# A change to a kernel

A Trainium2 kernel in raw Bass. Each change is traced through the code before it is run; then its result is given, and at the end why.

## The inputs

From the reference program:

~~~python
D_MODEL = 1024
BATCH = 1
SEQ = 1024
DEPTH = 1
HEAD_DIM = 64
N_Q_HEADS = 8
N_KV_HEADS = 2
Q_PER_KV = N_Q_HEADS // N_KV_HEADS
ATTN_WIDTH = N_Q_HEADS * HEAD_DIM
KV_WIDTH = N_KV_HEADS * HEAD_DIM
WINDOW = 128
BLOCK = 128
ROPE_THETA = 500000.0
ROT_DIM = HEAD_DIM // 4
POOL_WINDOWS = (2, 4, 8, 16)
N_POOL_GROUPS = len(POOL_WINDOWS)
POOL_WIDTH = D_MODEL - ATTN_WIDTH
POOL_GROUP_WIDTH = POOL_WIDTH // N_POOL_GROUPS
MIX_WIDTH = ATTN_WIDTH + POOL_WIDTH
IN_PROJ_WIDTH = ATTN_WIDTH + 2 * KV_WIDTH + POOL_WIDTH
D_FF = 2816
FFN_RESIDUAL_WEIGHT = 0.5
LN_EPS = 1e-5
DEEPNORM_ALPHA = (2.0 * DEPTH) ** 0.25
DEEPNORM_BETA = (8.0 * DEPTH) ** -0.25
N_SUBLAYERS = 3
ADA_WIDTH = 3 * N_SUBLAYERS * D_MODEL
NEG_INF = -1e30
kernel_name = "hymba_swa_sink_multiscale_pool_macaron_deepnorm_adaln"
_drawn_inputs = setup_inputs
def setup_inputs(seed: int = 0) -> dict:
    key = jax.random.key(seed)
    ks = jax.random.split(key, 24)
    L, D = DEPTH, D_MODEL
    def nrm(k, shape, scale):
        return jax.random.normal(k, shape, jnp.float32) * scale
    v_cols = jnp.ones((IN_PROJ_WIDTH,), jnp.float32).at[
        ATTN_WIDTH + KV_WIDTH:ATTN_WIDTH + 2 * KV_WIDTH].set(DEEPNORM_BETA)
    return {
        "x": nrm(ks[0], (BATCH, SEQ, D), 1.0),
        "c": nrm(ks[1], (BATCH, D), 1.0),
        "w_ada": nrm(ks[2], (L, D, ADA_WIDTH), 0.1 * D ** -0.5),
        "b_ada": nrm(ks[3], (L, ADA_WIDTH), 0.01),
        "ffn1_w1": nrm(ks[4], (L, D, D_FF), D ** -0.5),
        "ffn1_w3": nrm(ks[5], (L, D, D_FF), D ** -0.5),
        "ffn1_w2": nrm(ks[6], (L, D_FF, D), DEEPNORM_BETA * D_FF ** -0.5),
        "ln1_g": 1.0 + nrm(ks[7], (L, D), 0.05),
        "ln1_b": nrm(ks[8], (L, D), 0.05),
        "w_in": nrm(ks[9], (L, D, IN_PROJ_WIDTH), D ** -0.5) * v_cols,
        "b_in": nrm(ks[10], (L, IN_PROJ_WIDTH), 0.01),
        "attn_sinks": nrm(ks[11], (L, N_Q_HEADS), 0.5),
        "w_pool": nrm(ks[12], (L, N_POOL_GROUPS, POOL_GROUP_WIDTH, POOL_GROUP_WIDTH), POOL_GROUP_WIDTH ** -0.5),
        "pool_scale": 1.0 + nrm(ks[13], (L, POOL_WIDTH), 0.1),
        "w_out": nrm(ks[14], (L, MIX_WIDTH, D), DEEPNORM_BETA * MIX_WIDTH ** -0.5),
        "b_out": nrm(ks[15], (L, D), 0.01),
        "ln2_g": 1.0 + nrm(ks[16], (L, D), 0.05),
        "ln2_b": nrm(ks[17], (L, D), 0.05),
        "ffn2_w1": nrm(ks[18], (L, D, D_FF), D ** -0.5),
        "ffn2_w3": nrm(ks[19], (L, D, D_FF), D ** -0.5),
        "ffn2_w2": nrm(ks[20], (L, D_FF, D), DEEPNORM_BETA * D_FF ** -0.5),
        "ln3_g": 1.0 + nrm(ks[21], (L, D), 0.05),
        "ln3_b": nrm(ks[22], (L, D), 0.05),
    }
def setup_inputs(seed=0):
    import zlib
    import numpy as np
    out = dict(_drawn_inputs(seed))
    spreads = {}
    factors = {'b_ada': 8.0, 'b_in': 21.408, 'attn_sinks': 30.059, 'b_out': 7.036}
    for name, (base, spread) in spreads.items():
        noise = np.random.default_rng([zlib.crc32(name.encode()), seed]).standard_normal(out[name].shape)
        drawn = base * np.exp(spread * noise) if base else spread * noise
        out[name] = __import__('jax').numpy.asarray(drawn.astype(out[name].dtype))
    for name, factor in factors.items():
        out[name] = (out[name] * factor).astype(out[name].dtype)
    return out
~~~

## The kernel

This version passes the check below. Parts that the changes do not touch are left out, as marked.

~~~python
import concourse.bass as bass
from concourse import mybir
from contextlib import ExitStack
P = 128
D = 1024
S = 1024
H = 512
KC = D // P
FF = 2816
ITER = FF // (2 * P)
HEAD = 64
NH = 8
WIN = (2, 4, 8, 16)
PAD = 16
ALPHA = 2.0 ** 0.25
EPS = 1e-5
# ... lines 17 to 21 left out
MIX0 = 2 * ITER
ADA_EARLY = 2
ADA_UNITS = NVEC - ADA_EARLY
V_BADA, V_LN, V_BOUT, V_BIN, V_PS = 0, 72, 120, 128, 138
NV = 142
C_A, C_B, C_AG, C_AB, C_GATE, C_N = 0, 8, 16, 24, 32, 40
# ... lines 28 to 32 left out
NZ = 10
OUT0 = 2 * NZ
OUT_DMAS = 3
def pair_dmas(n):
    if n < MIX0 or n >= PAIR0[1]:
        return 2
    m = 2 * (n - MIX0)
    if m < OUT0:
        return sum(Z_DMAS[Z_ORDER[m // NZ][m % NZ + j][0]] for j in range(2))
# ... lines 42 to 47 stand in the diff
def layer(nc, t, o_out):
    f32, f32r, u32 = mybir.dt.float32, mybir.dt.float32r, mybir.dt.uint32
    ALU, ACT, AX = mybir.AluOpType, mybir.ActivationFunctionType, mybir.AxisListType
# ... lines 51 to 60 left out
    u_hi = at("u_hi", [P, KC, S], f32r)
    u_lo = at("u_lo", [P, KC, S], f32r)
    acc = at("acc", [P, KC, S], f32)
    w_raw = [at(f"w_raw{s}", [P, 2, KC, P], f32) for s in range(2)]
    w_hi = [at(f"w_hi{s}", [P, 2, KC, P], f32r) for s in range(2)]
    w_lo = [at(f"w_lo{s}", [P, 2, KC, P], f32r) for s in range(2)]
    hid = at("hid", [P, 4, PAD + H], f32)
    scratch = at("scratch", [P, 3, D], f32)
    ident = at("ident", [P, P], f32)
    ones = at("ones", [P, P], f32)
    mean_w = at("mean_w", [P, P], f32)
    vec = at("vec", [P, NV], f32)
    mods = at("mods", [P, NVEC * KC], f32)
    coef = at("coef", [P, 4 * C_N], f32)
# ... lines 75 to 77 left out
    var_eps = small[:, 4:8]
# ... lines 79 to 110 left out
    with ctx:
        ps = ctx.enter_context(nc.psum_tensor("ps", [P, 8, H], f32))
        def sem(name):
            return ctx.enter_context(nc.semaphore(name))
# ... lines 115 to 125 left out
        ab_done, silu_ok, g_ok, gh_ok, gl_ok = (sem(n) for n in ("ab_done", "silu_ok", "g_ok", "gh_ok", "gl_ok"))
        f_done, f_used = sem("f_done"), sem("f_used")
        ada_tile = [sem("ada_tile0"), sem("ada_tile1")]
        ada_acc, ada_red = sem("ada_acc"), sem("ada_red")
        ln_sum, ln_mean, ln_cent, ln_sq, sq_used = (sem(n) for n in ("ln_sum", "ln_mean", "ln_cent", "ln_sq", "sq_used"))
        ln_var, ln_veps, ln_rstd, ln_diag, ln_bc, ln_t = (sem(n) for n in ("ln_var", "ln_veps", "ln_rstd", "ln_diag", "ln_bc", "ln_t"))
        u32_ok, uh_ok, ul_ok, acc_ok = (sem(n) for n in ("u32_ok", "uh_ok", "ul_ok", "acc_ok"))
        z_done, z_used, o_used = sem("z_done"), sem("z_used"), sem("o_used")
        sink_in, tab_in, rope_in, mask_ok, sink_ok = sem("sink_in"), sem("tab_in"), sem("rope_in"), sem("mask_ok"), sem("sink_ok")
        shuf_ok, rope_s, rope_c, rope_ok = sem("shuf_ok"), sem("rope_s"), sem("rope_c"), sem("rope_ok")
        v_t, v_ok = sem("v_t"), sem("v_ok")
        pad_ok, win_ok, diff_ok, carry_ok = sem("pad_ok"), sem("win_ok"), sem("diff_ok"), sem("carry_ok")
        pool_done, ph_ok, pl_ok = sem("pool_done"), sem("ph_ok"), sem("pl_ok")
# ... lines 139 to 145 stand in the diff
        def new_input(st, c):
            if st == 0:
                return acc[:, c, tok(1)]
            return x_u32[:, c % 2] if st == 1 else scratch[:, 1 + c % 2, 0:H]
# ... lines 150 to 152 left out
        def load_ffn_pair(sp, f, i, j):
            for a, w in enumerate((w1[f], w3[f])):
                src = w.rearrange("(k p) n -> p k n", p=P)[:, :, bass.ds(i * (2 * P) + j * P, P)]
                sp.dma_start(w_raw[j][:, a], src).then_inc(raw_in[j], 16)
        def load_w2(sp, f, i):
            src = w2[f].rearrange("(m j p) n -> m p j n", p=P, j=2)[bass.ds(i, 1)]
            sp.dma_start(w2_raw[:, :, :], src.rearrange("m p j n -> (m p) j n")).then_inc(w2_in, 16)
        def load_mix_pair(sp, n):
            for j in range(2):
                m = 2 * (n - MIX0) + j
                dst = w_raw[n % 2][:, j]
                if m < OUT0:
                    kind, c = Z_ORDER[m // NZ][m % NZ]
                    src = t["w_in"].rearrange("(k p) n -> p k n", p=P)
# ... lines 167 to 173 left out
                else:
                    col = (m - OUT0) % KC * P
                    wo = t["w_out"][:, col:col + P]
                    for a in range(2):
                        src = wo[a * 4 * HEAD:(a + 1) * 4 * HEAD].rearrange("(c d) n -> d c n", d=HEAD)
# ... lines 179 to 183 left out
        def _(sp):
# ... lines 185 to 210 left out
            for n in range(MIX0 + 2, PAIR0[1]):
                sp.wait_ge(wl_ok, n - 1)
                load_mix_pair(sp, n)
            for j in range(2):
                sp.wait_ge(wl_ok, PAIR0[1] + j - 1)
                load_ffn_pair(sp, 1, 0, j)
            sp.wait_ge(yl_ok, 16)
            sp.wait_ge(pl_ok, 8)
            load_w2(sp, 1, 0)
            with sp.Fori(0, ITER - 1) as i:
# ... lines 221 to 227 stand in the diff
                sp.wait_ge(stored[s], 16 * (2 * KC // 4))
        @block.gpsimd
        def _(pool):
            pool.memset(ident[:, :], 0.0).then_inc(small_ok, 1)
            pool.memset(ones[:, :], 1.0).then_inc(small_ok, 1)
            pool.memset(mean_w[:, :], 1.0 / D).then_inc(small_ok, 1)
# ... lines 234 to 271 left out
        def split_product(pe, out, w_h, w_l, x_h, x_l, start, stop):
            pe.matmul(out, w_h, x_h, start=start, stop=False)
            pe.matmul(out, w_h, x_l, start=False, stop=False)
# ... lines 275 to 295 stand in the diff
                    pe.wait_ge(w2l_ok, 2 * (ITER * f + i) + 2)
                for d in range(d0, d1):
                    above(pe, f_used, 2 * KC * (ITER * f + i) + KC * h + d - 1)
                    out = ps[:, 4 + d % 2]
                    for j in range(2):
                        mm = split_product(pe, out, w2_hi[:, j, d * P:(d + 1) * P], w2_lo[:, j, d * P:(d + 1) * P],
                                           g_hi[:, h, j], g_lo[:, h, j], j == 0, j == 1)
                    mm.then_inc(f_done, 1)
            def ada_reduce(i):
                pe.wait_ge(ada_acc, KC * i + KC)
                for c in range(KC):
# ... lines 307 to 313 stand in the diff
                for b in range(4):
                    mm = pe.matmul(ps[:, 7, b:b + 1], scratch[:, 0, H + b * P:H + (b + 1) * P], mean_w[:, 0:1], start=True, stop=True)
                mm.then_inc(ln_var, 1)
            def spread(s):
                pe.wait_ge(ln_diag, s + 1)
                pe.matmul(ps[:, 7], ones[:, :], scratch[:, 1, 0:H], start=True, stop=True).then_inc(ln_bc, 1)
            pe.wait_ge(const_ok, 1)
            pe.wait_ge(c_in, 16)
            pe.transpose(ps[:, 3, 0:KC], c_rows[:, :], ident[0:KC, 0:KC]).then_inc(c_tr, 1)
# ... lines 323 to 325 left out
            def x_transpose(r):
                h, c = r // KC, r % KC
                above(pe, ul_ok, r - 3)
                for b in range(4):
                    mm = pe.transpose(ps[:, 4 + r % 4, b * P:(b + 1) * P], x_nat[:, 4 * h + b, c * P:(c + 1) * P], ident[:, :])
                mm.then_inc(x_tr, 1)
            for v in (1, 0):
                pe.wait_ge(early_acc[v], KC)
                for c in range(KC):
                    mm = pe.matmul(ps[:, 3, v * KC + c:v * KC + c + 1], acc[:, v, c * P:(c + 1) * P], ones[:, 0:1], start=True, stop=True)
            mm.then_inc(mod0_ps, 1)
# ... lines 337 to 340 left out
            def ffn(f):
                if f == 0:
                    def more_x(r0, r1):
# ... lines 344 to 350 stand in the diff
                    up(0, 0, 1, 1)
                    ada_reduce(0)
# ... lines 353 to 362 stand in the diff
                def steady(i, ada):
                    up(f, i, 0, 0)
                    up(f, i, 1, 0)
                    down(f, i - 1, 1)
                    up(f, i, 0, 1)
# ... lines 368 to 374 left out
                with pe.Fori(ADA_UNITS if f == 0 else 1, ITER - 1) as i:
                    steady(i, False)
                i, s = ITER - 1, 4 * f
# ... lines 378 to 403 stand in the diff
                    mm = pe.transpose(ps[:, 4 + 2 * h, b * P:(b + 1) * P], v_tr[:, b * P:(b + 1) * P], ident[:, :])
                mm.then_inc(v_t, 1)
            def scores(n):
# ... lines 407 to 411 left out
                for c in range(4):
                    out = ps[:, 2 + c // 2, c % 2 * 2 * P:(c % 2 + 1) * 2 * P]
                    k0, out = (0, out[:, P:]) if b == 0 else ((b - 1) * P, out)
                    mm = pe.matmul(out, q_sb[rows, c, q0:q0 + P], k_sb[rows, k0:(b + 1) * P], start=True, stop=True)
                mm.then_inc(sc_done, 1)
            def transposes(n):
                pe.wait_ge(prob_ok, n + 1)
                for c in range(4):
                    mm = pe.transpose(ps[:, 4, c * P:(c + 1) * P], probs[:, c], ident[:, :])
                mm.then_inc(t_done, 1)
            def values(n):
# ... lines 423 to 426 left out
                mm = pe.matmul(ps[:, 5], v_sb[:, b], pt[:, 0], start=True, stop=(b == 0))
                if b > 0:
                    mm = pe.matmul(ps[:, 5], v_sb[:, b - 1], pt[:, 1], start=False, stop=True)
                mm.then_inc(pv_done, 1)
            def pool_mix(r):
                pe.wait_ge(diff_ok, r + 1)
                pe.wait_ge(tab_in, 32)
# ... lines 434 to 456 stand in the diff
                    v_transposes(1)
                if 1 <= s <= 8:
# ... lines 459 to 471 left out
                if s >= 1:
                    values(7 + s)
# ... lines 474 to 482 stand in the diff
                    spread(2)
            ffn(1)
# ... lines 485 to 498 stand in the diff
        @block.scalar
        def _(act):
            def w_split(n, slot, landed, used):
                if used is not None:
                    act.wait_ge(*used)
                act.wait_ge(raw_in[slot], landed)
                act.activation(w_hi[slot][:, :, :, :], w_raw[slot][:, :, :, :], ACT.Copy).then_inc(wh_ok, 1)
            def w2_split(f, i):
                above(act, f_done, 2 * KC * (ITER * f + i))
                act.wait_ge(w2_in, 16 * (ITER * f + i + 1))
                for j in range(2):
                    act.activation(w2_hi[:, j], w2_raw[:, j], ACT.Copy).then_inc(w2h_ok, 1)
            def silu(f, i, j, h):
                e = 4 * (ITER * f + i) + 2 * h + j
                act.wait_ge(ab_done, 2 * e + 1)
                act.activation(hid[:, j, 0:H], ps[:, 2 * j], ACT.Silu).then_inc(silu_ok, 1)
            def gate_hi(f, i, j, h):
                e = 4 * (ITER * f + i) + 2 * h + j
# ... lines 517 to 543 stand in the diff
                    (1, 4, t["b_in"][:, 512:IN_W], 6), (1, 10, t["pool_scale"], 4)]
            for r, row, src, n in rows:
                act.dma_start(vec_rows[r][row:row + n, :], src.rearrange("a (n p) -> (a n) p", p=P)).then_inc(vec_in, 16)
            for a in range(2):
                src = t["b_in"][:, a * 256:(a + 1) * 256].rearrange("a (c d) -> (a c) d", d=HEAD)
                act.dma_start(vec_rows[1][0:4, a * HEAD:(a + 1) * HEAD], src).then_inc(vec_in, 16)
# ... lines 550 to 553 left out
            def ffn(f):
                st, s = 4 * f, 4 * f - 1
                last = ITER - 1
                if f == 0:
# ... lines 558 to 560 left out
                    for c in range(KC):
                        input_hi(1, c)
                        if c == 3:
                            silu(0, 0, 0, 0)
# ... lines 565 to 579 stand in the diff
                        gate_hi(f, i, j, 1)
                        w_split(None, j, raw_count(PAIR0[f] + j) + 32 * (i + 1),
                                (ab_done, 8 * (ITER * f + i) + 6 + 2 * j))
# ... lines 583 to 589 left out
                with act.Fori(1, last) as i:
                    steady(i)
                for j in range(2):
# ... lines 593 to 603 stand in the diff
                    w_split(MIX0 + 1, 1, raw_count(MIX0 + 1), (ab_done, 8 * last + 8))
            ffn(0)
            def next_pair(m):
                n = MIX0 + m // 2 + 2
                w_split(n, n % 2, raw_count(n), (z_done, m + 1))
            def drain(m):
                h = m // NZ
                kind, c = Z_ORDER[h][m % NZ]
                act.wait_ge(z_done, m + 1)
# ... lines 613 to 644 left out
            def attn_hi(n):
                b, rows = n // 2, slice(n % 2 * HEAD, (n % 2 + 1) * HEAD)
                act.wait_ge(pv_done, n + 1)
                act.activation(u_hi[rows, 0:4, b * P:(b + 1) * P], ps[rows, 5].rearrange("p (c q) -> p c q", c=4), ACT.Copy).then_inc(yh_ok, 1)
            def pool_hi(r):
                h, g = r // 4, r % 4
                act.wait_ge(pool_done, r + 1)
                act.activation(u_hi[:, 4 + g, tok(h)], ps[:, 7], ACT.Copy, scale=vec[:, V_PS + g:V_PS + g + 1]).then_inc(ph_ok, 1)
            for c in range(KC):
                input_hi(2, c)
# ... lines 655 to 660 stand in the diff
            next_pair(3)
            v_store(0)
# ... lines 663 to 669 left out
                    drain(7)
                    next_pair(7)
# ... lines 672 to 677 stand in the diff
                    exps(s)
                drain(NZ + s)
# ... lines 680 to 697 left out
            squares(2)
            next_pair(OUT0 + KC + 1)
            next_pair(OUT0 + KC + 3)
            for c in range(KC):
# ... lines 702 to 714 stand in the diff
            def w_low(slot, n):
                dve.wait_ge(wh_ok, n + 1)
                dve.tensor_tensor(w_lo[slot][:, :, :, :], w_raw[slot][:, :, :, :], w_hi[slot][:, :, :, :].bitcast(f),
                                  ALU.subtract).then_inc(wl_ok, 1)
            def w2_low(f_, i):
                for j in range(2):
                    dve.wait_ge(w2h_ok, 2 * (ITER * f_ + i) + j + 1)
                    dve.tensor_tensor(w2_lo[:, j], w2_raw[:, j], w2_hi[:, j].bitcast(f), ALU.subtract).then_inc(w2l_ok, 1)
            def gated(f_, i, j, h):
                e = 4 * (ITER * f_ + i) + 2 * h + j
                dve.wait_ge(silu_ok, e + 1)
                dve.wait_ge(ab_done, 2 * e + 2)
                above(dve, gl_ok, e - 1)
# ... lines 728 to 734 stand in the diff
                    dve.wait_ge(f_done, q + 1)
# ... lines 736 to 741 stand in the diff
                    above(dve, ada_red, i)
                    dve.tensor_scalar(scratch[:, 2], scratch[:, k % 2], c_act[:, k:k + 1], None, ALU.mult).then_inc(ada_acc, 1)
                else:
                    dve.wait_ge(ada_acc, KC * i + k)
                    dve.scalar_tensor_tensor(scratch[:, 2], scratch[:, k % 2], c_act[:, k:k + 1], scratch[:, 2],
                                             ALU.mult, ALU.add).then_inc(ada_acc, 1)
# ... lines 748 to 756 left out
            def coefs(st):
                cf = C_N * st
# ... lines 759 to 768 left out
                if st == 1:
                    bias = vec[:, V_BOUT:V_BOUT + KC]
                    coef_op(dve.tensor_tensor, small[:, 56:64], gate, bias, ALU.mult)
                    coef_op(dve.tensor_tensor, ab, ab, small[:, 56:64], ALU.add)
                else:
                    coef_op(dve.tensor_scalar, gate, gate, 0.5, None, ALU.mult)
# ... lines 775 to 826 stand in the diff
                    low(KC - 1)
            dve.wait_ge(cact_ok, 1)
            for v in (1, 0):
                for k in range(KC):
                    dve.wait_ge(ada_in[v * KC + k], 16)
                    if k == 0:
                        dve.tensor_scalar(acc[:, v], ada_sb[v][:, k], c_act[:, k:k + 1], None, ALU.mult).then_inc(early_acc[v], 1)
                    else:
                        dve.wait_ge(early_acc[v], k)
                        dve.scalar_tensor_tensor(acc[:, v], ada_sb[v][:, k], c_act[:, k:k + 1], acc[:, v],
                                                 ALU.mult, ALU.add).then_inc(early_acc[v], 1)
            dve.wait_ge(vec_t, 2)
            dve.tensor_copy(vec[:, :], ps[:, 2, 0:NV]).then_inc(vec_ok, 1)
# ... lines 840 to 847 left out
            def ffn(f_):
                last = ITER - 1
                if f_ == 0:
# ... lines 851 to 868 left out
                    ada_store(0)
                    dve.wait_ge(mod_ok, 2)
# ... lines 871 to 885 stand in the diff
                    if ada:
                        for k in range(6, KC):
                            ada_step(i, k)
                    gated(f_, i, 1, 1)
# ... lines 890 to 917 left out
                with dve.Fori(ADA_UNITS if f_ == 0 else 1, last) as i:
                    steady(i, False)
                s = 4 * f_
                gated(f_, last, 0, 0)
# ... lines 922 to 958 stand in the diff
                dve.wait_ge(rope_in, 32 * (h + 1))
                tmp = hid[:, r % 2, 0:H]
                above(dve, rope_ok, r - 1)
# ... lines 962 to 965 left out
                dve.tensor_tensor(tmp, tmp, rope[:, 1], ALU.mult).then_inc(rope_s, 1)
                dve.tensor_tensor(x, x, rope[:, 0], ALU.mult).then_inc(rope_c, 1)
# ... lines 968 to 976 left out
            def windows(r):
# ... lines 978 to 981 left out
                n, src = 1, x
# ... lines 983 to 1035 left out
            def masked_t(n):
                dve.wait_ge(t_done, n + 1)
                above(dve, pv_done, n)
                for a in range(2):
                    dve.tensor_tensor(pt[:, a], ps[:, 4].rearrange("p (c q) -> p c q", c=4),
                                      own_t[:, a].unsqueeze(1).broadcast_to([P, 4, P]), ALU.mult).then_inc(pt_ok, 1)
            def attn_low(n):
                b, rows = n // 2, slice(n % 2 * HEAD, (n % 2 + 1) * HEAD)
                dve.wait_ge(yh_ok, n + 1)
                dve.tensor_tensor(u_lo[rows, 0:4, b * P:(b + 1) * P], ps[rows, 5].rearrange("p (c q) -> p c q", c=4),
                                  u_hi[rows, 0:4, b * P:(b + 1) * P].bitcast(f), ALU.subtract).then_inc(yl_ok, 1)
# ... lines 1047 to 1054 stand in the diff
            dve.wait_ge(f_used, 2 * KC * ITER)
            total(1)
            dve.memset(pool_in[:, :, 0:PAD], 0.0).then_inc(pad_ok, 1)
# ... lines 1058 to 1095 left out
            for s in range(9):
# ... lines 1097 to 1105 left out
                if s < 7 and s % 2 == 0:
                    next_pair(OUT0 + 1 + s)
                if s >= 5:
                    pool_low(s - 1)
                    if s < 8:
# ... lines 1111 to 1120 stand in the diff
            deviation(2)
            diagonal(2)
            out_residual(OUT0 + KC + 3)
            next_pair(OUT0 + KC + 3)
            input_chunks(4, 0, 3)
            out_residual(OUT0 + KC + 4)
            input_chunks(4, 3, 6)
            out_residual(OUT0 + KC + 5)
            next_pair(OUT0 + KC + 5)
            input_chunks(4, 6, KC)
# ... lines 1131 to 1144 stand in the diff
    import numpy as np
    rot = HEAD // 4
# ... lines 1147 to 1171 left out
~~~

## The check

Each version is built for the chip and then run in the instruction-level simulator with its race detector on. The run must end, and the outputs must be finite and agree with the reference within bounds. A version can fail by a data race, a semaphore race, a deadlock, NaN or inf, wrong values, a read of memory that it has not written, or a refusal by the build. The simulator fills memory that was never written with NaN and refuses most reads of bytes that still belong to an earlier tile.

## Change 1, to the kernel above

~~~diff
--- before.py
+++ after.py
@@ -42,6 +42,8 @@
     return 2 * OUT_DMAS
 def raw_count(n):
     return 16 * sum(pair_dmas(x) for x in range(n % 2, n + 1, 2))
+def sum_count(s):
+    return (KC - 1) * (s + 1) if s < 1 else (KC - 1) * s + 1
 def above(eng, sem, n):
     if not isinstance(n, int) or n > 0:
         eng.wait_ge(sem, n)
@@ -139,7 +141,8 @@
         sc_done, prev_ok, sel_ok, max_ok, neg_ok, sd_ok = (sem(n) for n in ("sc_done", "prev_ok", "sel_ok", "max_ok", "neg_ok", "sd_ok"))
         exp_ok, den_ok, rec_ok, prob_ok = sem("exp_ok"), sem("den_ok"), sem("rec_ok"), sem("prob_ok")
         t_done, pt_ok, pv_done, yh_ok, yl_ok = (sem(n) for n in ("t_done", "pt_ok", "pv_done", "yh_ok", "yl_ok"))
-        fin_ok, fin_t, fin_sb = sem("fin_ok"), sem("fin_t"), sem("fin_sb")
+        fin_ok, fin_t = sem("fin_ok"), sem("fin_t")
+        fin_sb = [sem("fin_sb0"), sem("fin_sb1")]
         stored = [sem(f"stored{i}") for i in range(4)]
         def tok(h):
             return slice(h * H, (h + 1) * H)
@@ -221,7 +224,7 @@
                 prefetch(1, i)
             for r in range(2 * KC):
                 h, c = r // KC, r % KC
-                sp.wait_ge(fin_sb, r + 1)
+                sp.wait_ge(fin_sb[r % 2], r // 2 + 1)
                 dst = o_out[h * H:(h + 1) * H, c * P:(c + 1) * P].rearrange("(b p) n -> p b n", p=P)
                 sp.dma_start(dst, w_raw[0][:, r % 4 // 2, 4 * (r % 2):4 * (r % 2) + 4]).then_inc(stored[r % 4], 16)
             for s in range(4):
@@ -275,21 +278,34 @@
             return pe.matmul(out, w_l, x_h, start=False, stop=stop)
         @block.tensor
         def _(pe):
-            def chunk_product(out, slot, a, h, stage=None):
+            def chunk_product(out, slot, a, h, inside=None):
                 for k in range(KC):
-                    if stage is not None:
-                        pe.wait_ge(ul_ok, KC * stage + k + 1)
                     mm = split_product(pe, out, w_hi[slot][:, a, k], w_lo[slot][:, a, k],
                                        u_hi[:, k, tok(h)], u_lo[:, k, tok(h)], k == 0, k == KC - 1)
+                    if inside and k in inside:
+                        inside[k]()
                 return mm
-            def up(f, i, j, h, stage=None, between=None):
+            def staged_product(out, slot, h, stage, done, inside=None):
+                for k in range(KC):
+                    pe.wait_ge(ul_ok, KC * stage + k + 1)
+                    for a in range(2):
+                        mm = split_product(pe, ps[:, out + a], w_hi[slot][:, a, k], w_lo[slot][:, a, k],
+                                           u_hi[:, k, tok(h)], u_lo[:, k, tok(h)], k == 0, k == KC - 1)
+                        if k == KC - 1:
+                            mm.then_inc(done, 1)
+                    if inside and k in inside:
+                        inside[k]()
+            def up(f, i, j, h, stage=None, between=None, inside=None):
                 e = 4 * (ITER * f + i) + 2 * h + j
                 pe.wait_ge(wl_ok, PAIR0[f] + 2 * i + j + 1)
                 above(pe, g_ok, e - 1)
-                chunk_product(ps[:, 2 * j], j, 0, h, stage).then_inc(ab_done, 1)
+                if stage is not None:
+                    staged_product(2 * j, j, h, stage, ab_done, inside)
+                    return
+                chunk_product(ps[:, 2 * j], j, 0, h).then_inc(ab_done, 1)
                 if between:
                     between()
-                chunk_product(ps[:, 2 * j + 1], j, 1, h).then_inc(ab_done, 1)
+                chunk_product(ps[:, 2 * j + 1], j, 1, h, inside).then_inc(ab_done, 1)
             def down(f, i, h, d0=0, d1=KC):
                 if d0 == 0:
                     pe.wait_ge(gl_ok, 4 * (ITER * f + i) + 2 * h + 2)
@@ -307,7 +323,7 @@
                     mm = pe.matmul(ps[:, 6, c:c + 1], scratch[:, 2, c * P:(c + 1) * P], ones[:, 0:1], start=True, stop=True)
                 mm.then_inc(ada_red, 1)
             def mean(s):
-                pe.wait_ge(ln_sum, s + 1)
+                pe.wait_ge(ln_sum, sum_count(s))
                 pe.matmul(ps[:, 6], mean_w[:, :], scratch[:, 0, 0:H], start=True, stop=True).then_inc(ln_mean, 1)
             def variance(s):
                 pe.wait_ge(sq_used, KC * (s + 1))
@@ -344,7 +360,8 @@
                         pe.wait_ge(x_in1, 16)
                         for r in range(r0, r1):
                             x_transpose(r)
-                    up(0, 0, 0, 0, stage=0, between=lambda: more_x(KC, KC + 4))
+                    up(0, 0, 0, 0, stage=0)
+                    more_x(KC, KC + 4)
                     up(0, 0, 1, 0, between=lambda: more_x(KC + 4, KC + 6))
                     more_x(KC + 6, 2 * KC)
                     up(0, 0, 0, 1, stage=1)
@@ -353,10 +370,8 @@
                     down(0, 0, 0)
                 else:
                     pe.wait_ge(o_used, 2 * KC)
-                    up(1, 0, 0, 0, stage=4)
-                    mean(3)
-                    up(1, 0, 1, 0, between=lambda: variance(3))
-                    spread(3)
+                    up(1, 0, 0, 0, stage=4, inside={0: lambda: mean(3)})
+                    up(1, 0, 1, 0, between=lambda: variance(3), inside={4: lambda: spread(3)})
                     down(1, 0, 0)
                     up(1, 0, 0, 1, stage=5)
                     up(1, 0, 1, 1)
@@ -378,26 +393,27 @@
                 up(f, i, 0, 0)
                 up(f, i, 1, 0)
                 down(f, i - 1, 1)
-                up(f, i, 0, 1)
-                down(f, i, 0)
-                up(f, i, 1, 1, between=lambda: mean(s))
+                up(f, i, 0, 1, between=lambda: down(f, i, 0), inside={2: lambda: mean(s)})
+                up(f, i, 1, 1)
+                variance(s)
                 down(f, i, 1, 0, 2)
-                variance(s)
-                down(f, i, 1, 2, 5)
                 spread(s)
-                down(f, i, 1, 5, KC)
+                down(f, i, 1, 2, KC)
             ffn(0)
-            def project(m, stage=None):
+            def project(m, stage=None, inside=None):
                 if m < 2:
                     pe.wait_ge(g_ok, 4 * ITER)
                 elif m - 2 < OUT0:
-                    pe.wait_ge(z_used, m - 1)
+                    pe.wait_ge(z_used, m - 1 + (stage is not None))
                 else:
                     pe.wait_ge(o_used, m - 1 - OUT0)
                 if m % 2 == 0:
                     pe.wait_ge(wl_ok, MIX0 + m // 2 + 1)
                 h = m // NZ if m < OUT0 else (m - OUT0) // KC
-                chunk_product(ps[:, m % 2], m // 2 % 2, m % 2, h, stage).then_inc(z_done, 1)
+                if stage is not None:
+                    staged_product(0, m // 2 % 2, h, stage, z_done)
+                else:
+                    chunk_product(ps[:, m % 2], m // 2 % 2, m % 2, h, inside).then_inc(z_done, 1)
             def v_transposes(h):
                 pe.wait_ge(z_used, NZ * h + 2)
                 for b in range(4):
@@ -434,23 +450,25 @@
                 above(pe, pl_ok, r)
                 pe.matmul(ps[:, 7], w_pool[:, r % 4], hid[:, 2 + r % 2, PAD:], start=True, stop=True).then_inc(pool_done, 1)
             project(0, stage=2)
-            project(1)
-            mean(1)
-            for m in range(2, 5):
-                project(m)
-                if m == 3:
-                    v_transposes(0)
+            project(2, inside={3: lambda: mean(1)})
+            project(3)
+            v_transposes(0)
+            project(4)
+            project(5)
             variance(1)
-            project(5)
+            project(6)
             spread(1)
-            for m in range(6, NZ):
+            for m in range(7, NZ):
                 project(m)
             for s in range(NZ):
                 if 1 <= s <= 8:
                     transposes(s - 1)
                 if s < 8:
                     scores(s)
-                project(NZ + s, stage=3 if s == 0 else None)
+                if s == 0:
+                    project(NZ, stage=3)
+                elif s > 1:
+                    project(NZ + s)
                 if s < 4:
                     pool_mix(s)
                 if s == 3:
@@ -474,9 +492,7 @@
             pe.wait_ge(yl_ok, 16)
             pe.wait_ge(pl_ok, 8)
             for m in range(KC):
-                project(OUT0 + KC + m)
-                if m == 0:
-                    mean(2)
+                project(OUT0 + KC + m, inside={0: lambda: mean(2)} if m == 0 else None)
                 if m == 2:
                     variance(2)
                 if m == 3:
@@ -485,14 +501,22 @@
             def finish(r):
                 h, c = r // KC, r % KC
                 pe.wait_ge(fin_ok, r + 1)
-                above(pe, fin_sb, r - 1)
+                above(pe, fin_sb[r % 2], r // 2)
                 for b in range(4):
                     mm = pe.transpose(ps[:, r % 2, b * P:(b + 1) * P], acc[:, c, h * H + b * P:h * H + (b + 1) * P], ident[:, :])
                 mm.then_inc(fin_t, 1)
-            for r in range(KC):
+            pe.wait_ge(g_ok, 8 * ITER)
+            for r in range(4):
                 finish(r)
             mean(5)
-            variance(5)
+            for r in range(4, KC):
+                finish(r)
+            for c in range(KC):
+                pe.wait_ge(ln_sq, KC * 5 + c + 1)
+                for b in range(4):
+                    mm = pe.matmul(ps[:, 2 + b, 0:1], scratch[:, 1 + c % 2, H + b * P:H + (b + 1) * P], mean_w[:, 0:1],
+                                   start=(c == 0), stop=(c == KC - 1))
+                mm.then_inc(sq_used, 1)
             spread(5)
             for r in range(KC, 2 * KC):
                 finish(r)
@@ -517,27 +541,41 @@
                 act.wait_ge(g_ok, e + 1)
                 above(act, f_done, 2 * KC * (ITER * f + i - 1) + KC * h + KC)
                 act.activation(g_hi[:, h, j], hid[:, 2 + j, 0:H], ACT.Copy).then_inc(gh_ok, 1)
-            def squares(s):
+            def squares(s, c0=0, c1=KC):
                 h = s % 2
-                for c in range(KC):
+                for c in range(c0, c1):
                     act.wait_ge(ln_cent, KC * s + c + 1)
                     if c >= 2:
                         act.wait_ge(sq_used, KC * s + c - 1)
                     act.activation(scratch[:, 1 + c % 2, H:], acc[:, c, tok(h)], ACT.Square).then_inc(ln_sq, 1)
             def input_hi(st, c):
                 h, n, cf = st % 2, KC * st + c, C_N * (st // 2)
-                act.wait_ge(u32_ok, n + 1)
                 if st < 2:
+                    act.wait_ge(u32_ok, n + 1)
                     act.activation(acc[:, c, tok(h)], ps[:, 4 + (KC * h + c) % 4], ACT.Copy, scale=ALPHA).then_inc(acc_ok, 1)
-                else:
+                    act.activation(u_hi[:, c, tok(h)], new_input(st, c), ACT.Copy).then_inc(uh_ok, 1)
+                    return
+                a, b = (coef[:, cf + x + c:cf + x + c + 1] for x in (C_A, C_B))
+                act.wait_ge(ln_t, n - 2 * KC + 1)
+                act.wait_ge(ul_ok, n - 1)
+                act.activation(new_input(st, c), acc[:, c, tok(h)], ACT.Identity, bias=b, scale=a).then_inc(u32_ok, 1)
+                act.activation(u_hi[:, c, tok(h)], acc[:, c, tok(h)], ACT.Identity, bias=b, scale=a).then_inc(uh_ok, 1)
+            def keep(st, c0=0, c1=KC):
+                h, cf = st % 2, C_N * (st // 2)
+                for c in range(c0, c1):
+                    act.wait_ge(uh_ok, KC * st + c + 1)
                     act.activation(acc[:, c, tok(h)], acc[:, c, tok(h)], ACT.Identity, bias=coef[:, cf + C_AB + c:cf + C_AB + c + 1],
                                    scale=coef[:, cf + C_AG + c:cf + C_AG + c + 1]).then_inc(acc_ok, 1)
-                act.activation(u_hi[:, c, tok(h)], new_input(st, c), ACT.Copy).then_inc(uh_ok, 1)
+            def affine(h, c):
+                s = 4 + h
+                g, b = (vec[:, V_LN + (4 + v) * KC + c:V_LN + (4 + v) * KC + c + 1] for v in range(2))
+                act.wait_ge(ln_t, KC * s + c + 1)
+                act.activation(acc[:, c, tok(h)], acc[:, c, tok(h)], ACT.Identity, bias=b, scale=g).then_inc(fin_ok, 1)
             def finish(r):
                 act.wait_ge(fin_t, r + 1)
                 above(act, stored[r % 4], 16 * (r // 4))
                 act.activation(w_raw[0][:, r % 4 // 2, 4 * (r % 2):4 * (r % 2) + 4], ps[:, r % 2].rearrange("p (b n) -> p b n", b=4),
-                               ACT.Copy).then_inc(fin_sb, 1)
+                               ACT.Copy).then_inc(fin_sb[r % 2], 1)
             act.dma_start(c_rows[:, :], t["c"].rearrange("a (n p) -> (a n) p", p=P)).then_inc(c_in, 16)
             rows = [(0, 0, t["b_ada"], 72), (0, 72, t["ln1_g"], 8), (0, 80, t["ln1_b"], 8), (0, 88, t["ln2_g"], 8),
                     (0, 96, t["ln2_b"], 8), (0, 104, t["ln3_g"], 8), (0, 112, t["ln3_b"], 8), (0, 120, t["b_out"], 8),
@@ -565,15 +603,17 @@
                             gate_hi(0, 0, 0, 0)
                     w2_split(0, 0)
                 else:
+                    squares(3, 0, 4)
                     silu(1, 0, 0, 0)
                     gate_hi(1, 0, 0, 0)
                     w2_split(1, 0)
-                    squares(3)
+                    squares(3, 4, KC)
                 silu(f, 0, 1, 0)
                 gate_hi(f, 0, 1, 0)
                 if f == 1:
                     for c in range(KC):
                         input_hi(5, c)
+                    keep(5)
                 def half1(i):
                     for j in range(2):
                         silu(f, i, j, 1)
@@ -593,11 +633,12 @@
                     silu(f, last, j, 0)
                     gate_hi(f, last, j, 0)
                 w2_split(f, last)
+                squares(4 * f, 0, 4)
                 silu(f, last, 0, 1)
                 gate_hi(f, last, 0, 1)
                 if f == 0:
                     w_split(MIX0, 0, raw_count(MIX0), (ab_done, 8 * last + 6))
-                squares(4 * f)
+                squares(4 * f, 4, KC)
                 silu(f, last, 1, 1)
                 gate_hi(f, last, 1, 1)
                 if f == 0:
@@ -655,6 +696,7 @@
             drain(0)
             drain(1)
             next_pair(1)
+            keep(2)
             squares(1)
             drain(2)
             drain(3)
@@ -672,6 +714,7 @@
             drain(8)
             drain(9)
             next_pair(9)
+            keep(3)
             for s in range(NZ):
                 if s < 8:
                     before_scores(s)
@@ -702,13 +745,24 @@
                 input_hi(4, c)
                 if c == 3:
                     next_pair(OUT0 + KC + 5)
+            keep(4)
             next_pair(OUT0 + KC + 7)
             ffn(1)
-            for r in range(KC):
+            for c in range(KC):
+                affine(0, c)
+            for r in range(0, 4, 2):
                 finish(r)
-            squares(5)
-            for r in range(KC, 2 * KC):
-                finish(r)
+            for c in range(KC):
+                act.wait_ge(ln_cent, KC * 5 + c + 1)
+                act.wait_ge(sq_used, KC * 5 + c - 1)
+                act.activation(scratch[:, 1 + c % 2, H:], acc[:, c, tok(1)], ACT.Square).then_inc(ln_sq, 1)
+                if c % 4 == 3:
+                    finish(4 + c // 4 * 2)
+            affine(1, 0)
+            for c in range(1, KC):
+                affine(1, c)
+                if c % 2 == 1:
+                    finish(KC + c - 1)
         @block.vector
         def _(dve):
             f = f32
@@ -728,7 +782,16 @@
                 dve.tensor_tensor(hid[:, 2 + j, 0:H], hid[:, j, 0:H], ps[:, 2 * j + 1], ALU.mult).then_inc(g_ok, 1)
                 dve.wait_ge(gh_ok, e + 1)
                 dve.tensor_tensor(g_lo[:, h, j], hid[:, 2 + j, 0:H], g_hi[:, h, j].bitcast(f), ALU.subtract).then_inc(gl_ok, 1)
-            def residual(f_, i, h, d0=0, d1=KC):
+            def add_total(s, d, used):
+                if d == 0:
+                    return
+                dve.wait_ge(*used)
+                own = sum_count(s - 1) if s else 0
+                first = scratch[:, 0, 0:H] if d > 1 else acc[:, 0, tok(s % 2)]
+                above(dve, ln_mean, s)
+                above(dve, ln_sum, own + d - 1)
+                dve.tensor_tensor(scratch[:, 0, 0:H], first, acc[:, d, tok(s % 2)], ALU.add).then_inc(ln_sum, 1)
+            def residual(f_, i, h, d0=0, d1=KC, s=None):
                 cf = C_N * (0 if f_ == 0 else 2) + C_GATE
                 for d in range(d0, d1):
                     q = 2 * KC * (ITER * f_ + i) + KC * h + d
@@ -736,6 +799,8 @@
                     above(dve, f_used, q + 1 - KC)
                     dve.scalar_tensor_tensor(acc[:, d, tok(h)], ps[:, 4 + d % 2], coef[:, cf + d:cf + d + 1], acc[:, d, tok(h)],
                                              ALU.mult, ALU.add).then_inc(f_used, 1)
+                    if s is not None:
+                        add_total(s, d, (f_used, q + 1))
             def ada_step(i, k):
                 dve.wait_ge(ada_tile[k % 2], 16 * (4 * i + k // 2 + 1))
                 if k == 0:
@@ -775,52 +840,53 @@
             def total(s):
                 h = s % 2
                 dve.tensor_reduce(scratch[:, 0, 0:H], acc[:, :, tok(h)].rearrange("p c n -> p n c"), AX.X, ALU.add).then_inc(ln_sum, 1)
-            def centre(s):
+            def add_square(s, c):
+                sq, sq_sum = scratch[:, 1 + c % 2, H:], scratch[:, 0, H:]
+                dve.wait_ge(ln_sq, KC * s + c + 1)
+                if c == 0:
+                    dve.tensor_copy(sq_sum, sq).then_inc(sq_used, 1)
+                else:
+                    dve.wait_ge(sq_used, KC * s + c)
+                    dve.tensor_tensor(sq_sum, sq_sum, sq, ALU.add).then_inc(sq_used, 1)
+            def centre(s, c0=0, c1=KC, sums=True):
                 h = s % 2
                 dve.wait_ge(ln_mean, s + 1)
-                sq_sum = scratch[:, 0, H:]
-                def add_square(c):
-                    dve.wait_ge(ln_sq, KC * s + c + 1)
-                    sq = scratch[:, 1 + c % 2, H:]
-                    if c == 0:
-                        dve.tensor_copy(sq_sum, sq).then_inc(sq_used, 1)
-                    else:
-                        dve.wait_ge(sq_used, KC * s + c)
-                        dve.tensor_tensor(sq_sum, sq_sum, sq, ALU.add).then_inc(sq_used, 1)
-                for c in range(KC):
+                for c in range(c0, c1):
                     dve.tensor_tensor(acc[:, c, tok(h)], acc[:, c, tok(h)], ps[:, 6], ALU.subtract).then_inc(ln_cent, 1)
-                    if c >= 2:
-                        add_square(c - 2)
-                add_square(KC - 2)
-                add_square(KC - 1)
+                    if c >= 2 and sums:
+                        add_square(s, c - 2)
+                if c1 == KC and sums:
+                    add_square(s, KC - 2)
+                    add_square(s, KC - 1)
             def deviation(s):
                 dve.wait_ge(ln_var, s + 1)
-                dve.tensor_scalar(var_eps, ps[:, 7, 0:4], EPS, None, ALU.add).then_inc(ln_veps, 1)
+                var = ps[:, 7, 0:4] if s < 5 else ps[:, 2:6, 0]
+                dve.tensor_scalar(var_eps, var, EPS, None, ALU.add).then_inc(ln_veps, 1)
             def diagonal(s):
                 dve.wait_ge(ln_rstd, s + 1)
                 dve.tensor_tensor(scratch[:, 1, 0:H].rearrange("p (b n) -> p b n", b=4),
                                   ident[:, :].unsqueeze(1).broadcast_to([P, 4, P]),
                                   rstd.unsqueeze(2).broadcast_to([P, 4, P]), ALU.mult).then_inc(ln_diag, 1)
-            def input_chunks(st, c0=0, c1=KC, tail=True):
+            def normal(s, c):
+                if c == 0:
+                    dve.wait_ge(ln_bc, s + 1)
+                src = acc[:, c, tok(s % 2)]
+                dve.tensor_tensor(src, src, ps[:, 7], ALU.mult).then_inc(ln_t, 1)
+            def input_chunks(st, c0=0, c1=KC):
                 h, cf = st % 2, C_N * (st // 2)
                 def low(c):
                     dve.wait_ge(uh_ok, KC * st + c + 1)
+                    dve.wait_ge(u32_ok, KC * st + c + 1)
                     dve.tensor_tensor(u_lo[:, c, tok(h)], new_input(st, c), u_hi[:, c, tok(h)].bitcast(f),
                                       ALU.subtract).then_inc(ul_ok, 1)
                 for c in range(c0, c1):
-                    a, b = (coef[:, cf + x + c:cf + x + c + 1] for x in (C_A, C_B))
                     if st < 2:
+                        a, b = (coef[:, cf + x + c:cf + x + c + 1] for x in (C_A, C_B))
                         dve.wait_ge(x_tr, KC * st + c + 1)
-                        src = ps[:, 4 + (KC * h + c) % 4]
+                        above(dve, ul_ok, KC * st + c - 1)
+                        dve.tensor_scalar(new_input(st, c), ps[:, 4 + (KC * h + c) % 4], a, b, ALU.mult, ALU.add).then_inc(u32_ok, 1)
                     else:
-                        s = st - 2
-                        if c == 0:
-                            dve.wait_ge(ln_bc, s + 1)
-                        src = acc[:, c, tok(h)]
-                        dve.tensor_tensor(src, src, ps[:, 7], ALU.mult).then_inc(ln_t, 1)
-                        dve.wait_ge(ln_t, KC * s + c + 1)
-                    above(dve, ul_ok, KC * st + c - 1)
-                    dve.tensor_scalar(new_input(st, c), src, a, b, ALU.mult, ALU.add).then_inc(u32_ok, 1)
+                        normal(st - 2, c)
                     if c >= 1:
                         low(c - 1)
                 if c1 == KC:
@@ -871,15 +937,21 @@
                     coef_op(dve.tensor_scalar, coef[:, C_GATE:C_GATE + KC], mods[:, 2 * KC:3 * KC], 1.0, None, ALU.add)
                     coef_op(dve.tensor_scalar, coef[:, C_GATE:C_GATE + KC], coef[:, C_GATE:C_GATE + KC], 0.5, None, ALU.mult)
                 else:
-                    total(3)
+                    centre(3, 0, 4)
                     gated(1, 0, 0, 0)
                     w2_low(1, 0)
-                    centre(3)
+                    centre(3, 4, KC)
                     deviation(3)
                     diagonal(3)
                     gated(1, 0, 1, 0)
-                    input_chunks(5)
-                    residual(1, 0, 0)
+                    input_chunks(5, 0, 2)
+                    dve.wait_ge(acc_ok, KC * 5)
+                    for c in range(KC):
+                        residual(1, 0, 0, c, c + 1)
+                        if c % 2 == 1 and c < 6:
+                            input_chunks(5, c // 2 + 2, c // 2 + 3)
+                    input_chunks(5, 5, KC)
+                    dve.wait_ge(acc_ok, KC * 6)
                 def half1(i, ada=False):
                     gated(f_, i, 0, 1)
                     w_low(0, PAIR0[f_] + 2 * i + 2)
@@ -922,37 +994,29 @@
                 gated(f_, last, 1, 0)
                 residual(f_, last - 1, 1)
                 w2_low(f_, last)
+                residual(f_, last, 0, s=s)
+                centre(s, 0, 4)
                 gated(f_, last, 0, 1)
-                if f_ == 0:
-                    w_low(0, MIX0)
-                residual(f_, last, 0)
-                dve.wait_ge(f_used, 2 * KC * (ITER * f_ + last) + KC)
-                total(s)
-                centre(s)
+                centre(s, 4, KC)
                 gated(f_, last, 1, 1)
-                residual(f_, last, 1, 0, 2)
+                residual(f_, last, 1, 0, 1)
                 deviation(s)
                 diagonal(s)
-                residual(f_, last, 1, 2, 5)
                 if f_ == 0:
+                    residual(0, last, 1, 1, 4)
+                    w_low(0, MIX0)
+                    for c in range(4, KC):
+                        residual(0, last, 1, c, c + 1)
+                        input_chunks(2, c - 4, c - 3)
                     w_low(1, MIX0 + 1)
-                    input_chunks(2, 0, 3)
-                    residual(0, last, 1, 5, KC)
-                    input_chunks(2, 3, KC)
+                    input_chunks(2, 4, KC)
                 else:
-                    last_chunks(0, 0, 3)
-                    residual(1, last, 1, 5, KC)
-                    last_chunks(0, 3, KC)
-            def last_chunks(h, c0, c1):
-                s = 4 + h
-                for c in range(c0, c1):
-                    if c == 0:
-                        dve.wait_ge(ln_bc, s + 1)
-                    g, b = (vec[:, V_LN + (4 + v) * KC + c:V_LN + (4 + v) * KC + c + 1] for v in range(2))
-                    src = acc[:, c, tok(h)]
-                    dve.tensor_tensor(src, src, ps[:, 7], ALU.mult).then_inc(ln_t, 1)
-                    dve.wait_ge(ln_t, KC * s + c + 1)
-                    dve.tensor_scalar(src, src, g, b, ALU.mult, ALU.add).then_inc(fin_ok, 1)
+                    residual(1, last, 1, 1, 3, s=5)
+                    for c in range(3, KC):
+                        residual(1, last, 1, c, c + 1, s=5)
+                        normal(4, c - 3)
+                    for c in range(KC - 3, KC):
+                        normal(4, c)
             ffn(0)
             def rotate(r, x):
                 h = r // 5
@@ -1047,8 +1111,10 @@
             def out_residual(m):
                 d, h = (m - OUT0) % KC, (m - OUT0) // KC
                 dve.wait_ge(z_done, m + 1)
+                dve.wait_ge(acc_ok, KC * (3 + h))
                 dve.scalar_tensor_tensor(acc[:, d, tok(h)], ps[:, m % 2], coef[:, C_N + C_GATE + d:C_N + C_GATE + d + 1],
                                          acc[:, d, tok(h)], ALU.mult, ALU.add).then_inc(o_used, 1)
+                add_total(2 + h, d, (o_used, m - OUT0 + 1))
             def next_pair(m):
                 n = MIX0 + m // 2 + 2
                 w_low(n % 2, n)
@@ -1111,10 +1177,9 @@
                         windows(s)
                 if s >= 1:
                     attn_low(7 + s)
-            dve.wait_ge(o_used, KC)
-            total(2)
+            centre(2, 0, 4)
             out_residual(OUT0 + KC)
-            centre(2)
+            centre(2, 4, KC)
             out_residual(OUT0 + KC + 1)
             next_pair(OUT0 + KC + 1)
             out_residual(OUT0 + KC + 2)
@@ -1131,14 +1196,24 @@
             out_residual(OUT0 + KC + 6)
             out_residual(OUT0 + KC + 7)
             next_pair(OUT0 + KC + 7)
-            dve.wait_ge(o_used, 2 * KC)
             ffn(1)
-            dve.wait_ge(f_used, 4 * KC * ITER)
-            total(5)
-            centre(5)
+            def finish(r):
+                dve.wait_ge(fin_t, r + 1)
+                above(dve, stored[r % 4], 16 * (r // 4))
+                dve.tensor_copy(w_raw[0][:, r % 4 // 2, 4 * (r % 2):4 * (r % 2) + 4],
+                                ps[:, r % 2].rearrange("p (b n) -> p b n", b=4)).then_inc(fin_sb[r % 2], 1)
+            for r in (1, 3):
+                finish(r)
+            centre(5, 0, KC, sums=False)
+            for r in (5, 7):
+                finish(r)
             deviation(5)
             diagonal(5)
-            last_chunks(1, 0, KC)
+            for c in range(KC):
+                normal(5, c)
+                if c >= 3 and c % 2 == 1:
+                    finish(KC + c - 2)
+            finish(2 * KC - 1)
 _PARAMS = ["w_ada", "b_ada", "ffn1_w1", "ffn1_w3", "ffn1_w2", "ln1_g", "ln1_b", "w_in", "b_in", "attn_sinks", "w_pool",
            "pool_scale", "w_out", "b_out", "ln2_g", "ln2_b", "ffn2_w1", "ffn2_w3", "ffn2_w2", "ln3_g", "ln3_b"]
 def _tables():
~~~

### Trace

1. Hunks in order.
 - `sum_count(s)`: new `ln_sum` targets 7, 8, 15, 22, 29, 36 for s = 0..5.
 - `fin_sb` becomes two semaphores by r parity; SP waits `fin_sb[r % 2]` at `r // 2 + 1`.
 - PE `staged_product` fills banks `out` and `out + 1` per k; `inside` callbacks are added to `chunk_product` and `up`.
 - `mean` waits on `sum_count(s)`.
 - PE ffn head and tail are reordered (`mean`, `variance`, `spread`, `down`).
 - `project` with a stage covers two m; the projection order changes and `project(NZ + 1)` is dropped.
 - PE end: `finish` is split, and the s = 5 variance is accumulated in banks 2 to 5, with `sq_used` incremented by PE.
 - ACT: ranged `squares`, `input_hi` from `acc`, `keep`, `affine`, even `finish` calls, a new s = 5 squares loop.
 - DVE: `add_total`, ranged `centre`, `normal`, `acc_ok` waits, odd `finish` calls.

2. Does `ln_sum` reach its targets? For s = 0, `residual(f_, last, 0, s=s)` calls `add_total` for d = 1..7, giving 7. `total(1)` gives 8. `out_residual` adds 7 for s = 2 and 7 for s = 3 (15, 22). The ffn(1) residuals add 7 for s = 4 (29) and 7 for s = 5 (36; d = 0 adds nothing). These equal `sum_count`. The wait `above(dve, ln_sum, own + d - 1)` orders each read of the running sum after its write, and `above(dve, ln_mean, s)` orders the overwrite after the previous `mean`.

3. `staged_product` in `up`: can bank 2j+1 still be read by an earlier `gated`? `above(pe, g_ok, e - 1)` covers event e-2, the last earlier `up` to use both banks. Both products increment `ab_done`, in order a = 0, a = 1, matching `2 * e + 1` and `2 * e + 2`. The two groups lie in different banks, so neither start flag clears the other's bits.

4. `project(0, stage=2)` yields `z_done` 1 and 2; `project(2)` follows. `project(NZ, stage=3)` waits `z_used` at 10 - 1 + 1 = 10, so m = 8 and m = 9 have left banks 0 and 1; it yields 11 and 12, and s = 1 is skipped. `project(6)` now precedes `spread(1)`; it needs `z_used` 5 and `wl_ok` MIX0 + 4. The ACT and DVE lines supplying some of these are left out, so this place stays undecided.

5. `input_hi` for st >= 2: ACT waits `ln_t` at n - 15, so the normalised chunk exists. The slot of c - 2 is free by `act.wait_ge(ul_ok, n - 1)`. At c = 0 that is KC*st - 1, covering the previous stage's c = 6, which for st >= 3 used slot 1. The overwrite of `diagonal`'s bytes follows `ln_bc`, which `normal` waited for. The Vector subtract waits both `uh_ok` and `u32_ok`.

6. `keep` counts `acc_ok`: 16 after st 0 and 1, then 24, 32, 40, 48. `out_residual` waits 24 and 32; ffn(1) waits 40 before the first h = 0 residual and 48 before the later h = 1 ones. `acc` is therefore ordered between ACT and DVE.

7. Ffn tail, could it cycle? PE runs `down(last, 0)` between the two products of `up(last, 0, 1)`, then `mean(s)` at k = 2. DVE's `residual(last, 0)` and `add_total` need only that `down`; `centre(s, 0, 4)` then waits `ln_mean`. ACT's `squares(4 * f, 0, 4)` at c = 2 needs one `add_square`, made inside `centre(s, 0, 4)` at c = 2. Neither `silu` nor `gated` of (0, 1) is needed before `mean`. `variance` follows all eight `add_square` calls, which DVE issues before `gated(last, 1, 1)`. The tail moves on.

8. Head of ffn(1): `mean(3)` at k = 0 needs `ln_sum` 22, complete because `o_used` 16 was awaited and the last `add_total` has no PE dependency. `squares(3, 0, 4)`, `silu`, `w2_split`, `squares(3, 4, KC)` match DVE's `centre(3, 0, 4)`, `gated`, `w2_low`, `centre(3, 4, KC)`. `spread(3)` at k = 4 of the second product needs only `ln_diag`, which DVE reaches before `gated(1, 0, 1, 0)`.

9. Now the end, with numbers. By s = 4 `sq_used` is 8 * 5 = 40. For s = 5 DVE calls `centre(5, 0, KC, sums=False)`, so it adds none. The increments of s = 5 come only from PE's loop holding `mm.then_inc(sq_used, 1)`, which stands after `for r in range(4, KC): finish(r)`.

10. PE `finish(r)` waits `above(pe, fin_sb[r % 2], r // 2)`. r = 0, 1 have no wait. r = 2 needs `fin_sb[0]` >= 1 from ACT `finish(0)`; r = 3 needs `fin_sb[1]` >= 1 from DVE `finish(1)`. `mean(5)` goes at `ln_sum` 36. r = 4 needs `fin_sb[0]` >= 2, from ACT `finish(2)`; r = 5 needs `fin_sb[1]` >= 2, from DVE `finish(3)`. All these arrive. r = 6 needs `fin_sb[0]` >= 3, hence ACT `finish(4)`.

11. When does ACT issue `finish(4)`? ACT first runs `for r in range(0, 4, 2): finish(r)`, then its squares loop. c = 0 waits `sq_used` 39 and c = 1 waits 40; both pass. c = 2 waits `act.wait_ge(sq_used, KC * 5 + c - 1)`, that is 41. `finish(4)` comes only at `if c % 4 == 3`, after c = 3, which needs 42.

12. Could something else supply 41? PE's first matmul group for c = 0 would, but PE is at `finish(6)` ahead of it in program order. The Trainium skill's tensor engine page says that matmuls keep program order and only weight loads are pulled ahead, so the later group cannot overtake a blocked transpose. DVE does `finish(1)`, `finish(3)`, `centre(5)`, `finish(5)`, `finish(7)`: it touches `fin_sb[1]` only and stops at `finish(7)` for `fin_t` 8. SP only waits. The cycle is closed: PE r = 6 waits for ACT `finish(4)`, ACT c = 2 waits for PE's variance loop.

13. The remaining new operands: `affine` uses per-partition `vec` columns; `deviation(5)` reads `ps[:, 2:6, 0]`, one PSUM input; `finish` on DVE copies fp32 PSUM to SBUF. Each is legal. The four variance columns lie in four banks, so their accumulation groups stay separate.

14. Weighing: the sums, `acc` hand-offs and bank reuse close. The left-out neighbourhood of `project(6)` is a possible stop only. The cycle in steps 9 to 12 depends on no timing and is met on every schedule once the last `finish` calls begin. The forecast is a hang, with PE at `finish(6)` and ACT at the third square of stage 5.

Verdict before the run: it deadlocks (chance of passing: 3 in 100).

### Result

The version deadlocked.

~~~text
DeadlockException: Deadlock detected!
simulate(): machine quiescent with 15 timeline(s) still parked — deadlock:
  Core 0: PE waits for ACT, ACT waits for PE.
  The program has branches, so an instruction said to be still to come may never run.
  Core 0: PE is stuck at I-4343 (Matmult, kernel.py:506): fin_sb0 (Sem204) is 2 and must be >= 3. ACT I-5449 (Activation, kernel.py:577) would add 1, but comes 4 instructions after I-5443, where ACT is stuck; 5 more instructions would add to it.
  Core 0: ACT is stuck at I-5443 (Activation, kernel.py:758): sq_used (Sem155) is 40 and must be >= 41. PE I-4357 (Matmult, kernel.py:517) would add 1, but comes 12 instructions after I-4343, where PE is stuck; 7 more instructions would add to it.
  Core 0: PL is stuck at I-458 (TensorTensor, kernel.py:252): ln_veps (Sem157) is 5 and must be >= 6. DVE I-7773 (TensorScalarPtr, kernel.py:864) would add 1, but c
~~~

## Trying a fix

Steps 10 to 12 found it: line 506 is PE `finish(6)` wanting `fin_sb0` 3; line 758 is the stage 5 square c = 2 wanting `sq_used` 41. Behind it, removing `variance(5)` leaves `ln_var` at 5, while `deviation(5)` needs 6, hence PL's `ln_veps` stays 5.

~~~diff
--- before.py
+++ after.py
@@ -510,5 +510,5 @@
                 finish(r)
             mean(5)
-            for r in range(4, KC):
+            for r in range(4, 6):
                 finish(r)
             for c in range(KC):
@@ -517,5 +517,7 @@
                     mm = pe.matmul(ps[:, 2 + b, 0:1], scratch[:, 1 + c % 2, H + b * P:H + (b + 1) * P], mean_w[:, 0:1],
                                    start=(c == 0), stop=(c == KC - 1))
-                mm.then_inc(sq_used, 1)
+                mm.then_inc(sq_used if c < KC - 1 else ln_var, 1)
+            for r in range(6, KC):
+                finish(r)
             spread(5)
             for r in range(KC, 2 * KC):
~~~

Transposes 4 and 5 stay ahead of the sums, so ACT `finish(4)` can pass; transposes 6 and 7 follow them, when `fin_sb0` can be 3. ACT never needs `sq_used` above 46, so the last group can raise `ln_var` to 6 instead. DVE `finish(7)` still precedes `deviation(5)`, without a cycle. The remaining risk is a race or a wrong count earlier in the reordered kernel, near left-out lines such as those at `project(6)`, but the run reached the end stage. Chance of passing: 84 in 100.

The patched version passed the check.

The run confirms that both stops are gone; it was not made on a chip. The patch cures the fault, though neither hunk was run alone. It gives up issuing transposes 6 and 7 before the sums and the 48th `sq_used` increment. "hence PL's `ln_veps` stays 5" is false for the failing run: PE stood at `finish(6)`, so `fin_t` was 6 and DVE `finish(7)`, which needs 8, stopped DVE before `deviation(5)`.

## Why change 1 failed

The deciding rule comes from the code: each engine's own program order against its semaphore waits. Before the change ACT issued all eight `finish` calls of the first half before `squares(5)`, and DVE's `centre` supplied `sq_used`, so neither side waited behind the other.

The second fault follows from counting: a wait needs every increment it names, and the loop replaced `variance(5)` without its `ln_var` increment.

A chip would hang too; the Trainium skill's hang page lists unsatisfiable waits as a cause.

The trace in hindsight. The forecast was right, and steps 10 to 12 decided it. Step 13 checked the operands of `deviation(5)` but not its wait: `ln_var` reaches 5 through `variance` for s = 0 to 4, and the wait is for 6, so a second certain stop went unnoticed. The patched version does not have it. Step 4 left `project(6)` before `spread(1)` undecided because lines are left out; the failing run reached stage 5, so that order did not block it, and the patched version passed with it unchanged.

To carry over. When one engine's loop takes over a semaphore increment and the helper it replaces is dropped, follow each engine's program order through the interleaved waits, and list every increment the helper made (here `ln_var`) with the waits that still expect it.
